# A change to a kernel

A Trainium2 kernel in Tile for eight cores. Each change is traced through the code before it is run; then its result is given, and at the end why.

## The inputs

From the reference program:

~~~python
D_MODEL = 1024
BATCH = 1
SEQ = 1024
DEPTH = 1
N_META = 16
EPS = 1e-6
MLA_HEADS = 8
Q_LORA_RANK = 384
KV_LORA_RANK = 256
QK_NOPE_DIM = 128
QK_ROPE_DIM = 64
V_HEAD_DIM = 128
MLA_WIDTH = MLA_HEADS * V_HEAD_DIM
ROPE_THETA = 10000.0
Q_BLOCK = 128
HGRN_KEY_DIM = 128
HGRN_HEADS = D_MODEL // HGRN_KEY_DIM
HGRN_VAL_DIM = D_MODEL // HGRN_HEADS
HGRN_K_WIDTH = HGRN_HEADS * HGRN_KEY_DIM
HGRN_V_WIDTH = HGRN_HEADS * HGRN_VAL_DIM
CHUNK = 64
SUB_CHUNK = 16
N_SUB = CHUNK // SUB_CHUNK
HGRN_PAD = CHUNK - N_META
D_FF = -(-8 * D_MODEL // (3 * 256)) * 256
IN_SIZES = [Q_LORA_RANK, KV_LORA_RANK, QK_ROPE_DIM,
            HGRN_K_WIDTH, HGRN_K_WIDTH, HGRN_K_WIDTH, HGRN_V_WIDTH, HGRN_V_WIDTH,
            D_MODEL, D_MODEL]
IN_WIDTH = int(sum(IN_SIZES))
IN_SPLIT = [int(v) for v in np.cumsum(IN_SIZES)[:-1]]
kernel_name = "hybrid_mla_hgrn2_gated_encoder"
_drawn_inputs = setup_float32
def setup_float32(seed: int = 0) -> dict:
    key = jax.random.key(0)
    ks = jax.random.split(key, 20)
    f32 = jnp.float32
    nrm = lambda k, shape, fan_in: jax.random.normal(k, shape, f32) * fan_in ** -0.5
    gain = lambda k, shape: 1.0 + 0.02 * jax.random.normal(k, shape, f32)
    return {
        "x": jax.random.normal(ks[0], (BATCH, SEQ, D_MODEL), f32),
        "meta_tokens": jax.random.normal(ks[1], (N_META, D_MODEL), f32),
        "g_mix_pre": gain(ks[2], (DEPTH, D_MODEL)),
        "w_in": nrm(ks[3], (DEPTH, D_MODEL, IN_WIDTH), D_MODEL),
        "g_cq": gain(ks[4], (DEPTH, Q_LORA_RANK)),
        "g_ckv": gain(ks[5], (DEPTH, KV_LORA_RANK)),
        "w_uq": nrm(ks[6], (DEPTH, Q_LORA_RANK, MLA_HEADS * (QK_NOPE_DIM + QK_ROPE_DIM)), Q_LORA_RANK),
        "w_ukv": nrm(ks[7], (DEPTH, KV_LORA_RANK, MLA_HEADS * (QK_NOPE_DIM + V_HEAD_DIM)), KV_LORA_RANK),
        "lb_logits": 0.1 * jax.random.normal(ks[8], (DEPTH + 1, 2, HGRN_K_WIDTH), f32),
        "g_hgrn": gain(ks[9], (DEPTH, HGRN_VAL_DIM)),
        "w_o": nrm(ks[10], (DEPTH, D_MODEL, D_MODEL), D_MODEL),
        "g_mix_post": gain(ks[11], (DEPTH, D_MODEL)),
        "g_ffn_pre": gain(ks[12], (DEPTH, D_MODEL)),
        "w_gate": nrm(ks[13], (DEPTH, D_MODEL, D_FF), D_MODEL),
        "w_up": nrm(ks[14], (DEPTH, D_MODEL, D_FF), D_MODEL),
        "w_down": nrm(ks[15], (DEPTH, D_FF, D_MODEL), D_FF),
        "g_ffn_post": gain(ks[16], (DEPTH, D_MODEL)),
    }
def setup_float32(seed=0):
    import zlib
    import numpy as np
    out = dict(_drawn_inputs(seed))
    spreads = {}
    factors = {'meta_tokens': 2.798,
     'g_cq': 8.0,
     'g_ckv': 8.0,
     'lb_logits': 22.475,
     'g_hgrn': 25.128,
     'g_mix_post': 3.428,
     'g_ffn_pre': 3.474,
     'g_ffn_post': 17.473}
    for name, (base, spread) in spreads.items():
        noise = np.random.default_rng([zlib.crc32(name.encode()), seed]).standard_normal(out[name].shape)
        drawn = base * np.exp(spread * noise) if base else spread * noise
        out[name] = __import__('jax').numpy.asarray(drawn.astype(out[name].dtype))
    for name, factor in factors.items():
        out[name] = (out[name] * factor).astype(out[name].dtype)
    return out
def setup_inputs():
    return {k: jnp.asarray(v).astype(jnp.bfloat16) for k, v in setup_float32(0).items()}
~~~

## The kernel

This version passes the check below. Parts that the changes do not touch are left out, as marked.

~~~python
import numpy as np
import concourse.bass as bass
from concourse import mybir
from concourse.kernels.custom_comms.mesh import (
    tile_mesh_allgather_device,
    tile_mesh_alltoall_device,
)
from concourse.libnrt import (
    PhysicalAddress,
    get_dma_mask_from_physical,
    logical_to_physical_core_id,
)
BF = mybir.dt.bfloat16
F32 = mybir.dt.float32
U8 = mybir.dt.uint8
HF = mybir.dt.float16
AF = mybir.ActivationFunctionType
OP = mybir.AluOpType
AX = mybir.AxisListType
GROUPS = [list(range(8))]
L, T, M = 1040, 1024, 16
D = 1024
DFF = 2816
EPS = 1e-6
NJ = 8
SCALE = 192.0 ** -0.5
ALL = ("core_a", "core_b", "hbm")
def input_shard_spec():
    return {"w_uq": (None, None, ALL), "w_ukv": (None, None, ALL), "lb_logits": (None, None, ALL)}
def _tables():
    inv = 10000.0 ** (-np.arange(0, 64, 2, dtype=np.float32) / 64)
    ang = np.arange(L, dtype=np.float32)[:, None] * inv[None, :].astype(np.float32)
    cos, sin = np.cos(ang).T, np.sin(ang).T
    return np.concatenate([cos, cos, -sin, sin], axis=0).astype(np.float32)
def _bytes(shape, dt):
    n = int(np.prod(shape[1:])) * {BF: 2, HF: 2, F32: 4, U8: 1}[dt]
    return (n + 31) // 32 * 32
class Region:
    def __init__(self, pool, base, limit, name):
        self.pool, self.off, self.end, self.name = pool, base, base + limit, name
    def __call__(self, name, shape, dt):
        n = _bytes(shape, dt)
        assert self.off + n <= self.end, (self.name, name, self.off + n - self.end)
        t = self.pool.tile(list(shape), dt, name=name, tag=name, offset=self.off)
        self.off += n
        return t
def kernel(tc, ins, outs):
    nc = tc.nc
    V, S, G, PE, SY = nc.vector, nc.scalar, nc.gpsimd, nc.tensor, nc.sync
# ... lines 50 to 62 left out
    same = (sidx // 32) == (tidx // 32)
    mf = np.tile((same & (sidx <= tidx)).astype(np.uint8), (1, 4))
    mb = np.tile((same & (sidx >= tidx)).astype(np.uint8), (1, 4))
    mask_d = nc.inline_tensor(np.concatenate([mf, mb], axis=1), name="mask_tab")
    with tc.sbuf_pool(name="ar", bufs=1) as pool, tc.psum_pool(name="ps", bufs=1) as psp:
        E0, E_N = 0, 63488
# ... lines 69 to 71 left out
        RE = Region(pool, E0, E_N, "E")
        RH = Region(pool, H0, H_N, "H")
        RR = Region(pool, R0, R_N, "R")
        RC = Region(pool, C0, 212800 - C0, "C")
        turn = {"big": 0, "sml": 0}
        def bank(name, shape, dt, b):
            return psp.tile(list(shape), dt, name=name, tag=name, offset=2048 * b)
        def big(name):
            turn["big"] += 1
            return bank(name, [128, 1024], F32, 2 * (turn["big"] % 3))
        def sml(name, shape, dt):
            turn["sml"] += 1
            return bank(name, shape, dt, 6 + turn["sml"] % 2)
        xt = [None] * NJ
        def load_x(eng, j, n):
            t = RE("x%d" % j, [128, n, 1024], BF)
            eng.dma_start(t[:], x[j * 128:(j + n) * 128, :].rearrange("(b p) d -> p b d", p=128))
            for i in range(n):
                xt[j + i] = t[:, i, :]
        ident = RC("ident", [128, 128], BF)
# ... lines 92 to 108 left out
        def load_head(s):
            SY.dma_start(wh[:, :, s * 128:(s + 1) * 128], w7[:, :, s, bass.ds(pid * 128, 128)])
# ... lines 111 to 135 left out
        wo = RC("wo", [128, 8, 1024], BF)
        SY.dma_start(wo[:], ins["w_o"][0].rearrange("(k p) c -> p k c", p=128))
        hown = RC("hown", [128, 1024], BF)
        SY.dma_start(hown[:], x[bass.ds(pid * 128, 128), :])
        gpost = RC("gpost", [128, 1024], BF)
        SY.dma_start(gpost[:], ins["g_mix_post"][0].partition_broadcast(128))
        gpost2 = RC("gpost2", [128, 1024], BF)
# ... lines 143 to 145 left out
        def load_wg(k):
            wg[k] = pool.tile([128, DFF], BF, name="wg%d" % k, tag="wg%d" % k, offset=E0 + 2 * DFF * k)
            SY.dma_start(wg[k][:], wgs[:, k, :])
# ... lines 149 to 157 left out
        mhalf = RC("mhalf", [128, 8], F32)
# ... lines 159 to 162 left out
        def after(b, a):
            tc.add_manual_dep(b.ins, a.ins.name, nosync, reason="order")
            return b
        def rstd(o, i, eps):
            p, n = o.shape[0], o.shape[1]
            V.tensor_scalar(o, i, eps, None, OP.add)
            G.tensor_tensor(o, o, mhalf[0:p, 0:n], OP.pow)
        junk = RH("junk", [128, 1024], BF)
        junkv = pool.tile([128, 1024], BF, name="junkv", tag="junkv", offset=RH.off + 8256)
# ... lines 172 to 177 left out
        tiles = [(xt[j], 128, M + 128 * j) for j in range(8)] + [(meta_x[:], 16, 0)]
        tps = {}
        def nsq(idx, eng):
            src = tiles[idx][0]
            if eng is S:
                S.activation(junk[:], src, AF.Square, accum_out=ssx[:, idx:idx + 1])
            else:
                V.scalar_tensor_tensor(junkv[:], src, 1.0, src, OP.mult, OP.mult, accum_out=ssx[:, idx:idx + 1])
            G.tensor_scalar(rsx[:, idx:idx + 1], ssx[:, idx:idx + 1], D * EPS, None, OP.add)
            rs_last[0] = G.tensor_tensor(rsx[:, idx:idx + 1], rsx[:, idx:idx + 1], mhalf[:, 0:1], OP.pow)
        rs_last = [None]
        def ntr(idx):
            src, np_, col = tiles[idx]
            dg = dg_[idx % 3]
            V.tensor_scalar(dg[:, 0:np_], identh[:, 0:np_], rsx[:, idx:idx + 1], 32.0, OP.mult, OP.mult)
            tp = big("tp%d" % idx)[:].rearrange("p (k t) -> p k t", k=8)
            for k in range(8):
                PE.matmul(tp[:, k, 0:np_], src[:, k * 128:(k + 1) * 128], dg[:, 0:np_], start=True, stop=True)
            tps[idx] = tp
        def nev(idx, ks=7):
            src, np_, col = tiles[idx]
            tp = tps[idx]
            V.tensor_tensor(hnT[:, 0:ks, col:col + np_], tp[:, 0:ks, 0:np_], gmb[:, 0:ks, :].broadcast_to([128, ks, np_]), OP.mult)
            for k in range(ks, 8):
                S.activation(hnT[:, k, col:col + np_], tp[:, k, 0:np_], AF.Copy, scale=gmix[:, k:k + 1])
# ... lines 203 to 205 left out
        def lb_ops():
            V.tensor_tensor(lbd[:, 0:2], gmix[:, 8:10], gmix[:, 10:12], OP.subtract)
            V.tensor_tensor(lbd[:, 2:4], gmix[:, 10:12], gmix[:, 8:10], OP.subtract)
            S.activation(lb[:], lbd[:], AF.Sigmoid)
            V.tensor_scalar(noml[:], lb[:, 2:4], -1.0, None, OP.mult)
        def proj_m():
            pm = sml("pm", [128, 16], F32)
            for k in range(8):
                PE.matmul(pm[:], wh[:, k, 128:256], hnT[:, k, 0:M], start=(k == 0), stop=(k == 7))
            return lambda: S.activation(sg[0][:, 0:M], pm[:], AF.Sigmoid)
# ... lines 216 to 218 left out
        bm = RH("bm", [128, 16], F32)
        et_ = [RH("et%d" % i, [128, T], BF) for i in range(3)]
        def late(nm):
            o, shp = {"kq1": (wc_off, [128, T]), "th": (wc_off + 2048, [128, 8, 384]), "g1": (wc_off + 8192, [128, 8, 128])}[nm]
            return pool.tile(shp, BF, name="l_" + nm, tag="l_" + nm, offset=E0 + o)
        kk_ = [RR("k0", [128, L], BF), RR("k1", [128, T], BF)]
        qT = RR("qT", [128, T], BF)
        def proj_f(d, h):
            ps = sml("pf%d%d" % (d, h), [128, 512], F32)
            for k in range(8):
                PE.matmul(ps[:], wh[:, k, (1 + d) * 128:(2 + d) * 128], hnT[:, k, M + h * 512:M + (h + 1) * 512],
                          start=(k == 0), stop=(k == 7))
            o = (M if d == 0 else 0) + h * 512
            return lambda: S.activation(sg[d][:, o:o + 512], ps[:], AF.Sigmoid)
        ET = mybir.EngineType
        with tc.manual_schedule(engines={ET.PE, ET.Activation, ET.DVE, ET.Pool}):
            nsq(0, S)
            nsq(1, V)
# ... lines 237 to 275 left out
        for d in range(2):
            V.tensor_scalar(kk_[d][:], sg[d][:], noml[:, d:d + 1], lb[:, 2 + d:3 + d], OP.mult, OP.add)
        for d in range(2):
            ln_last = after(S.activation(sg[d][:], sg[d][:], AF.Ln, scale=lb[:, 2 + d:3 + d], bias=lb[:, d:d + 1]), sig_last)
# ... lines 280 to 282 left out
        after(G.tensor_copy(wuq[:, :, 224:256], wuq[:, :, 128:160]), pow_last)
        g2_ps = sml("g2_ps", [128, 14], BF)
        PE.transpose(g2_ps[:, 0:13], vec2[:, :], ident[0:13, 0:13])
        gc = RC("gc", [128, 5], F32)
        V.tensor_scalar(gc[:, 0:3], g2_ps[:, 0:3], float(384.0 ** 0.5), None, OP.mult)
        V.tensor_scalar(gc[:, 3:5], g2_ps[:, 3:5], 16.0, None, OP.mult)
        gffT = RC("gffT", [128, 8], F32)
        V.tensor_copy(gffT[:], g2_ps[:, 5:13])
        hT = RR("hT", [128, 8, 144], HF)
        V.tensor_copy(hT[:, :, 0:128], hnT[:, :, bass.ds(pid * 128 + M, 128)])
        V.tensor_copy(hT[:, :, 128:144], hnT[:, :, 0:M])
        pc = big("pc")
        pcs = [pc[:, 0:144], pc[:, 144:288], pc[:, 288:432], pc[:, 512:656], pc[:, 656:800], pc[:, 800:944]]
        for c in range(6):
            for k in range(8):
                PE.matmul(pcs[c], wc[:, k, c * 128:(c + 1) * 128], hT[:, k, :], start=(k == 0), stop=(k == 7))
        sqc = RR("sqc", [128, 5, 144], BF)
        S.activation(sqc[:, 0:3, :], pc[:, 0:432].rearrange("p (c t) -> p c t", c=3), AF.Square)
        S.activation(sqc[:, 3:5, :], pc[:, 512:800].rearrange("p (c t) -> p c t", c=2), AF.Square)
        ssc = sml("ssc", [128, 2, 144], F32)
        for c in range(3):
            PE.matmul(ssc[:, 0, :], ones[:], sqc[:, c, :], start=(c == 0), stop=(c == 2))
# ... lines 305 to 308 left out
        epc = RC("epc", [128, 2], F32)
        G.memset(epc[:, 0:1], 384 * EPS)
        G.memset(epc[:, 1:2], 256 * EPS)
        for i in range(2):
            ln_last = S.activation(lnc[:, i, :], ssc[:, i, :], AF.Ln, bias=epc[:, i:i + 1])
# ... lines 314 to 319 left out
        for c in range(5):
            r = rsc[:, 0 if c < 3 else 1, :]
            V.scalar_tensor_tensor(mine[:, c, :], pcs[c][:, 0:128], gc[:, c:c + 1], r[:, 0:128], OP.mult, OP.mult)
            if c >= 3:
                V.scalar_tensor_tensor(cmz[:, c - 3, 0:16], pcs[c][:, 128:144], gc[:, c:c + 1], r[:, 128:144], OP.mult, OP.mult)
        rkp = RR("rkp", [128, 144], HF)
        V.tensor_tensor(rkp[:], pcs[5], rk[:], OP.mult)
        pkr = sml("pkr", [128, 144], F32)
        PE.matmul(pkr[:], foldT[:], rkp[:], start=True, stop=True)
        V.tensor_copy(mine[:, 5, :], pkr[:, 0:128])
        V.tensor_copy(krT[:, 0:16], pkr[:, 128:144])
        every = RR("every", [128, 8, 768], HF)
        tile_mesh_allgather_device(tc, every[:], mine[:].rearrange("p c t -> p (c t)"), "R p f -> S p R f", replica_groups=GROUPS)
        pq = big("pq")
        sq_ = late("kq1")
        for h in range(2):
            sl = slice(h * 512, (h + 1) * 512)
            for k in range(8):
                PE.matmul(pq[:, sl], wh[:, k, 0:128], hnT[:, k, M + h * 512:M + (h + 1) * 512], start=(k == 0), stop=(k == 7))
            after(S.activation(sq_[:, sl], pq[:, sl], AF.Tanh, scale=0.5), exp0)
            V.scalar_tensor_tensor(qT[:, sl], sq_[:, sl], 1.0, pq[:, sl], OP.add, OP.mult)
        vT = RR("vT", [128, 8, 128], BF)
        vm = RC("vm", [128, 128], BF)
        th = late("th")
        Gt = RC("Gt", [128, 8, 128], BF)
        tga = RC("tga", [128, 8, 128], BF)
        pvm = sml("pvm", [128, 128], F32)
        for k in range(8):
            PE.matmul(pvm[:], hnT[:, k, 0:128], wh[:, k, 384:512], start=(k == 0), stop=(k == 7))
        V.tensor_copy(vm[:], pvm[:])
        g1 = late("g1")
        def gates(jp):
            ps = big("pg%d" % jp)
            for jj in range(2):
                j = 2 * jp + jj
                p5 = ps[:, jj * 512:(jj + 1) * 512]
                for k in range(8):
                    PE.matmul(p5, hnT[:, k, M + 128 * j:M + 128 * (j + 1)], wh[:, k, 384:896],
                              start=(k == 0), stop=(k == 7))
            p3 = ps[:].rearrange("p (j c) -> p j c", j=2)
            sl = slice(2 * jp, 2 * jp + 2)
            S.activation(vT[:, sl, :], p3[:, :, 0:128], AF.Copy)
            after(S.activation(th[:, sl, :], p3[:, :, 128:512], AF.Tanh, scale=0.5), exp0)
            V.scalar_tensor_tensor(g1[:, sl, :], th[:, sl, 0:128], 1.0, p3[:, :, 128:256], OP.add, OP.mult)
        rst1 = rst[:, :]
        V.tensor_tensor_scan(b_[0][:], rst1, sg[0][:, M:L], 0.0, OP.mult, OP.add)
        V.tensor_tensor_scan(b_[1][:, ::-1], rst1, sg[1][:, ::-1], 0.0, OP.mult, OP.add)
        V.tensor_tensor_scan(bm[:], ones[:, 0:16], sg[0][:, 0:M], 0.0, OP.mult, OP.add)
        dm = RH("dm", [128, 16], F32)
        V.tensor_scalar(dm[:], bm[:], -1.0, bm[:, 15:16], OP.mult, OP.add)
        em = RH("em", [128, 16], BF)
        after(S.activation(em[:], dm[:], AF.Exp), exp0)
        ksm = RC("ksm", [128, 128], BF)
        G.memset(ksm[:], 0.0)
        V.tensor_tensor(ksm[:, 0:M], em[:], kk_[0][:, 0:M], OP.mult)
        dt_ = [pool.tile([128, T], F32, name="dt%d" % i, tag="dt%d" % i, offset=sg_off[i]) for i in range(2)]
        cnt = [0, 0]
        def dtmp():
            cnt[0] += 1
            return dt_[cnt[0] % 2]
        def etmp():
            cnt[1] += 1
            return et_[cnt[1] % 3]
        def v4(t):
            return t[:].rearrange("p (n b c) -> p n b c", b=4, c=32)
        def v3(t):
            return t[:].rearrange("p (m c) -> p m c", c=32)
        Asb, kstT, qI, Sbf = [], [], [], []
        Abuf = [RH("A%d" % d, [128, 8, 128], BF) for d in range(2)]
        ktbuf = [RH("kstT%d" % d, [128, 8, 128], BF) for d in range(2)]
        qibuf = [RH("qI%d" % d, [128, T], BF) for d in range(2)]
        shoff = {}
        def SH(nm, d):
            if nm not in shoff:
                shoff[nm] = RH.off
                RH.off += 2048
                assert RH.off <= RH.end
            return pool.tile([128, T], BF, name="%s%d" % (nm, d), tag="%s%d" % (nm, d), offset=shoff[nm])
        dec = []
        def hgrn_dir(d):
            b, k, q = b_[d], kk_[d], qT
            ko = M if d == 0 else 0
            kv = k[:, ko:ko + T]
            mid = 15 if d == 0 else 16
            end = 31 if d == 0 else 0
            order = [0, 1, 2, 3] if d == 0 else [3, 2, 1, 0]
            dr = dtmp()
            V.tensor_tensor(v3(dr), v3(b), v3(b)[:, :, mid:mid + 1].broadcast_to([128, 32, 32]), OP.subtract)
# ... lines 408 to 415 left out
            if d == 0:
                V.tensor_tensor(v4(dp)[:, :, 1:4, :], v4(b)[:, :, 1:4, :], v4(b)[:, :, 0:3, 31:32].broadcast_to([128, 8, 3, 32]), OP.subtract)
                V.tensor_copy(v4(dp)[:, :, 0, :], v4(b)[:, :, 0, :])
            else:
                V.tensor_tensor(v4(dp)[:, :, 0:3, :], v4(b)[:, :, 0:3, :], v4(b)[:, :, 1:4, 0:1].broadcast_to([128, 8, 3, 32]), OP.subtract)
                V.tensor_copy(v4(dp)[:, :, 3, :], v4(b)[:, :, 3, :])
            eP = etmp()
            after(S.activation(eP[:], dp[:], AF.Exp), exp0)
            Db = RH("Db%d" % d, [128, 8, 4], F32)
            after(S.activation(Db[:], v4(dp)[:, :, :, end], AF.Exp), exp0)
            qP = SH("qP", d)
# ... lines 427 to 433 left out
            r0, r1, r2, r3 = order
            Nm = RH("Nm%d" % d, [128, 8, 4], F32)
            Mm = RH("Mm%d" % d, [128, 8, 4], F32)
            Km = RH("Km%d" % d, [128, 8, 4], F32)
            G.memset(Nm[:], 1.0)
            G.memset(Mm[:], 1.0)
# ... lines 440 to 442 left out
            G.tensor_tensor(Nm[:, :, r3], Nm[:, :, r2], Db[:, :, r2], OP.mult)
            dc = RH("dec%d" % d, [128, 8], F32)
            G.tensor_tensor(dc[:], Nm[:, :, r3], Db[:, :, r3], OP.mult)
            dec.append(dc)
            G.tensor_copy(Mm[:, :, r2], Db[:, :, r3])
            G.tensor_tensor(Mm[:, :, r1], Db[:, :, r3], Db[:, :, r2], OP.mult)
# ... lines 449 to 451 left out
            def mulb(eng, o, i, m):
                eng.tensor_tensor(v4(o), v4(i), m[:, :, :].unsqueeze(3).broadcast_to([128, 8, 4, 32]), OP.mult)
# ... lines 454 to 457 left out
            mulb(V, kst, ks, Mm)
            lo = slice(0, 2) if d == 0 else slice(2, 4)
            hi = slice(2, 4) if d == 0 else slice(0, 2)
            kq = SH("kq", d)
            V.tensor_tensor(v4(kq)[:, :, lo, :], v4(ks)[:, :, lo, :], Km[:, :, lo].unsqueeze(3).broadcast_to([128, 8, 2, 32]), OP.mult)
            V.tensor_tensor(v4(kq)[:, :, hi, :], v4(qP)[:, :, hi, :], Km[:, :, hi].unsqueeze(3).broadcast_to([128, 8, 2, 32]), OP.mult)
            A = Abuf[d]
            G.memset(A[:], 0.0)
            for half in range(2):
                pl1 = sml("pl1_%d%d" % (d, half), [128, 4, 128], F32)
                pl2 = sml("pl2_%d%d" % (d, half), [128, 4, 64], F32)
                for n4 in range(4):
                    n = half * 4 + n4
                    c = slice(n * 128, (n + 1) * 128)
                    PE.matmul(pl1[:, n4, :], ks[:, c], qP[:, c], start=True, stop=True)
                for n4 in range(4):
                    n = half * 4 + n4
                    c = slice(n * 128, (n + 1) * 128)
                    hc = slice(n * 128 + 64, n * 128 + 128) if d == 0 else slice(n * 128, n * 128 + 64)
                    PE.matmul(pl2[:, n4, :], kq[:, c], kq[:, hc], start=True, stop=True)
                hs = slice(half * 4, half * 4 + 4)
                if d == 0:
                    S.copy(A[0:64, hs, 64:128], pl2[0:64, :, :])
                    S.copy(A[0:32, hs, 32:64], pl1[0:32, :, 32:64])
                    S.copy(A[64:96, hs, 96:128], pl1[64:96, :, 96:128])
                else:
                    S.copy(A[64:128, hs, 0:64], pl2[64:128, :, :])
                    S.copy(A[32:64, hs, 0:32], pl1[32:64, :, 0:32])
                    S.copy(A[96:128, hs, 64:96], pl1[96:128, :, 64:96])
                pd = sml("pd%d%d" % (d, half), [128, 4, 128], F32)
                for n4 in range(4):
                    n = half * 4 + n4
                    c = slice(n * 128, (n + 1) * 128)
                    PE.matmul(pd[:, n4, :], kd[:, c], qd[:, c], start=True, stop=True)
                V.copy_predicated(A[:, hs, :], masks[:, d * 512:(d + 1) * 512].rearrange("p (n c) -> p n c", n=4), pd[:])
            Asb.append(A)
            kt = ktbuf[d]
            tp = sml("ktp%d" % d, [128, 8, 128], BF)
            for n in range(8):
                PE.transpose(tp[:, n, :], kst[:, n * 128:(n + 1) * 128], ident[:])
            S.copy(kt[:], tp[:])
            kstT.append(kt)
        gates(0)
        hgrn_dir(0)
        gates(1)
        gates(2)
        hgrn_dir(1)
        gates(3)
        qn = RR("qn", [128, T], HF)
        qr = RR("qr", [128, T], HF)
        rqp = RR("rqp", [128, T], HF)
        knT = RR("knT", [128, L], HF)
        pq2 = big("pq2")
        for h in range(2):
            for k in range(3):
                mv = every[:, 4 * h:4 * h + 4, k * 128:(k + 1) * 128]
                PE.matmul(pq2[:, h * 512:(h + 1) * 512], wuq[:, k, 128:256], mv, start=(k == 0), stop=(k == 2))
        V.tensor_tensor(rqp[:], pq2[:], rq[:], OP.mult)
        pk = big("pk")
        for h in range(2):
            for k in range(2):
                mv = every[:, 4 * h:4 * h + 4, 384 + k * 128:384 + (k + 1) * 128]
                PE.matmul(pk[:, h * 512:(h + 1) * 512], wukv[:, k, 0:128], mv, start=(k == 0), stop=(k == 1))
        S.copy(knT[:, M:L], pk[:])
        pq1 = big("pq1")
        for h in range(2):
            for k in range(3):
                mv = every[:, 4 * h:4 * h + 4, k * 128:(k + 1) * 128]
                PE.matmul(pq1[:, h * 512:(h + 1) * 512], wuq[:, k, 0:128], mv, start=(k == 0), stop=(k == 2))
        S.copy(qn[:], pq1[:])
        pqr = big("pqr")
        for h in range(2):
            PE.matmul(pqr[:, h * 512:(h + 1) * 512], foldT[:], rqp[:, h * 512:(h + 1) * 512], start=True, stop=True)
        S.copy(qr[:, :], pqr[:])
        vv = RC("vv", [128, 9, 130], BF)
        G.memset(vv[:, :, 128:130], 1.0)
        G.memset(vv[:, 8, 128:130], 0.0)
        G.memset(vv[0:M, 8, 128:130], 1.0)
        pmeta = big("pmeta")
        pkm = pmeta[:, 0:16]
        for k in range(2):
            PE.matmul(pkm, wukv[:, k, 0:128], cmz[:, k, 0:16], start=(k == 0), stop=(k == 1))
        V.tensor_copy(knT[:, 0:M], pkm)
        pv2 = pmeta[:, 512:640]
        for k in range(2):
            PE.matmul(pv2, cmz[:, k, :], wukv[:, k, 128:256], start=(k == 0), stop=(k == 1))
        V.tensor_copy(vv[:, 8, 0:128], pv2)
        V.tensor_copy(krT[:, M:L].rearrange("p (r t) -> p r t", r=8), every[:, :, 640:768])
        pv = big("pv")
        for n in range(8):
            for k in range(2):
                PE.matmul(pv[:, n * 128:(n + 1) * 128], every[:, n, 384 + k * 128:384 + (k + 1) * 128], wukv[:, k, 128:256],
                          start=(k == 0), stop=(k == 1))
        S.copy(vv[:, 0:8, 0:128], pv[:].rearrange("p (n c) -> p n c", n=8))
        mx = RC("mx", [128, 8], F32)
        nb = RC("nb", [128, 8], F32)
        rsm = RC("rsm", [128, 8], F32)
        St = [RC("St%d" % d, [128, 128], F32) for d in range(2)]
        Sbf = [RC("Sb%d" % d, [128, 8, 128], BF) for d in range(2)]
        tpm = bank("tpm", [128, 128], BF, 6)
        PE.transpose(tpm[:], ksm[:], ident[:])
        kmT = RH("kmT", [128, 128], BF)
        V.tensor_copy(kmT[:], tpm[:])
        pu = [bank("pu%d" % d, [128, 8, 128], F32, 4 + 2 * d) for d in range(2)]
        PE.matmul(pu[0][:, 7, :], kmT[:], vm[:], start=True, stop=True)
        for n in range(7):
            PE.matmul(pu[0][:, n, :], kstT[0][:, n, :], vT[:, n, :], start=True, stop=True)
        for n in range(7, 0, -1):
            PE.matmul(pu[1][:, n, :], kstT[1][:, n, :], vT[:, n, :], start=True, stop=True)
        def states():
            V.tensor_copy(St[0][:], pu[0][:, 7, :])
            V.tensor_copy(St[1][:], pu[1][:, 7, :])
            for i in range(7):
                G.tensor_copy(Sbf[0][:, i, :], St[0][:])
                V.scalar_tensor_tensor(St[0][:], St[0][:], dec[0][:, i:i + 1], pu[0][:, i, :], OP.mult, OP.add)
                G.tensor_copy(Sbf[1][:, 6 - i, :], St[1][:])
                if i < 6:
                    V.scalar_tensor_tensor(St[1][:], St[1][:], dec[1][:, 6 - i:7 - i], pu[1][:, 6 - i, :], OP.mult, OP.add)
            G.tensor_copy(Sbf[0][:, 7, :], St[0][:])
        states()
        psm = big("psm")[:, 0:128].rearrange("p (j m) -> p j m", j=8)
        for j in range(8):
            c = slice(j * 128, (j + 1) * 128)
            PE.matmul(psm[:, j, :], qn[:, c], knT[:, 0:M], start=True, stop=False)
            PE.matmul(psm[:, j, :], qr[:, c], krT[:, 0:M], start=False, stop=True)
        sm_ = RC("sm_", [128, 8, 16], F32)
        V.tensor_copy(sm_[:], psm)
        mxm = RC("mxm", [128, 8], F32)
        V.tensor_reduce(mxm[:], sm_[:], AX.X, OP.max)
        ghs = RC("ghs", [128, 128], BF)
        V.tensor_scalar(ghs[:], ghg[:], 0.25 * float(128.0 ** 0.5), None, OP.mult)
        V.scalar_tensor_tensor(g1[:], th[:, :, 256:384], 1.0, g1[:], OP.add, OP.mult)
        V.tensor_tensor(Gt[:], g1[:], ghs[:].unsqueeze(1).broadcast_to([128, 8, 128]), OP.mult)
        V.tensor_scalar(tga[:], th[:, :, 128:256], 0.5, 0.5, OP.mult, OP.add)
        G.tensor_scalar(gpost[:], gpost[:], 32.0, None, OP.mult)
        G.tensor_scalar(gpost2[:], gpost2[:], 32.0, None, OP.mult)
        AT = Region(pool, E0 + 45056, E_N - 45056, "AT")
        Pb = [AT("P%d" % i, [128, 9 * 128], BF) for i in range(3)]
# ... lines 596 to 601 left out
        osq = RC("osq", [128, 8, 128], BF)
        rr = RC("rr", [128, 8, 128], BF)
        sso = RC("sso", [128, 8], F32)
        rso = RC("rso", [128, 8], F32)
        mixT = RC("mixT", [128, 8, 128], BF)
        sps, tqs, poms, PTs, mas = {}, {}, {}, {}, {}
        def scores(j):
            c = slice(j * 128, (j + 1) * 128)
            ps = bank("s_%d" % j, [128, 1024], F32, 2 * (j % 2))
            for h in range(2):
                kc = slice(M + h * 512, M + (h + 1) * 512)
                PE.matmul(ps[:, h * 512:(h + 1) * 512], qn[:, c], knT[:, kc], start=True, stop=False)
                PE.matmul(ps[:, h * 512:(h + 1) * 512], qr[:, c], krT[:, kc], start=False, stop=True)
            V.tensor_reduce(mx[:, j:j + 1], ps[:], AX.X, OP.max)
            V.tensor_scalar(nb[:, j:j + 1], mx[:, j:j + 1], mxm[:, j:j + 1], -SCALE, OP.max, OP.mult)
            sps[j] = ps
        def exps(j):
            P = Pb[j % 3]
            S.activation(P[:, 0:T], sps[j][:], AF.Exp, scale=SCALE, bias=nb[:, j:j + 1])
            S.activation(P[:, T:L], sm_[:, j, :], AF.Exp, scale=SCALE, bias=nb[:, j:j + 1])
        def transp(j):
            P = Pb[j % 3]
            tq = bank("tq%d" % j, [128, 8, 128], BF, 4 + j % 2)
            pom = bank("pom%d" % j, [128, 512], F32, 6 + j % 2)
            mt = pom[:, 256:320].bitcast(BF)
            for n in range(9):
                PE.transpose(tq[:, n, :] if n < 8 else mt, P[:, n * 128:(n + 1) * 128], ident[:])
            tqs[j], poms[j] = (tq, mt), pom
        def evac(j):
            tq, mt = tqs[j]
            PT = pool.tile([128, 9, 128], BF, name="PT%d" % j, tag="PT%d" % j, offset=Tb[j % 3])
            S.copy(PT[:, 0:5, :], tq[:, 0:5, :])
            V.tensor_copy(PT[:, 5:8, :], tq[:, 5:8, :])
            V.tensor_copy(PT[:, 8, :], mt)
            PTs[j] = PT
        def pvmul(j):
            po = poms[j][:, 0:130]
            for n in range(9):
                PE.matmul(po, PTs[j][:, n, :], vv[:, n, :], start=(n == 0), stop=(n == 8))
            V.reciprocal(rsm[:, j:j + 1], po[:, 128:129])
            ma = pool.tile([128, 128], BF, name="ma%d" % j, tag="ma%d" % j, offset=mab + 256 * j)
            V.scalar_tensor_tensor(ma[:], po[:, 0:128], rsm[:, j:j + 1], tga[:, j, :], OP.mult, OP.mult)
            (V if j == 7 else G).tensor_tensor(ma[:], ma[:], rr[:, j, :], OP.add)
            mas[j] = ma
        def hgrn_out(g):
            po_ = bank("po_%d" % g, [128, 4, 128], F32, 6 + g)
            for m in range(4):
                n = 4 * g + m
                c = slice(n * 128, (n + 1) * 128)
                o = po_[:, m, :]
                PE.matmul(o, Asb[0][:, n, :], vT[:, n, :], start=True, stop=False)
                PE.matmul(o, Asb[1][:, n, :], vT[:, n, :], start=False, stop=False)
                if n < 7:
                    PE.matmul(o, qI[1][:, c], Sbf[1][:, n, :], start=False, stop=False)
                PE.matmul(o, qI[0][:, c], Sbf[0][:, n, :], start=False, stop=True)
            S.copy(osb[:, 4 * g:4 * g + 4, :], po_[:])
        def hgrn_norm():
            G.tensor_tensor(osq[:], osb[:], osb[:], OP.mult)
            V.tensor_reduce(sso[:], osq[:], AX.X, OP.add)
            G.tensor_scalar(rso[:], sso[:], 4 * 128 * EPS, None, OP.add)
            G.tensor_tensor(rso[:], rso[:], mhalf[:], OP.pow)
            G.tensor_tensor(rr[:], osb[:], Gt[:], OP.mult)
            G.tensor_tensor(rr[:], rr[:], rso[:].unsqueeze(2).broadcast_to([128, 8, 128]), OP.mult)
        with tc.manual_schedule(engines={ET.PE, ET.Activation, ET.DVE, ET.Pool}):
            scores(0)
            exps(0)
            scores(1)
            exps(1)
            for g in range(2):
                hgrn_out(g)
            for j in range(8):
                if j < 6:
                    scores(j + 2)
                transp(j)
                evac(j)
                if j < 6:
                    exps(j + 2)
                if j == 0:
                    hgrn_norm()
                else:
                    pvmul(j - 1)
            ptm = bank("ptm", [128, 8, 128], BF, 0)
            for j in range(7):
                PE.transpose(ptm[:, j, :], mas[j][:], ident[:])
            S.copy(mixT[:, 0:7, :], ptm[:, 0:7, :])
            pvmul(7)
            pt7 = bank("pt7", [128, 128], BF, 2)
            PE.transpose(pt7[:], mas[7][:], ident[:])
            V.tensor_copy(mixT[:, 7, :], pt7[:])
        mixR = RC("mixR", [128, 8, 128], BF)
        tile_mesh_alltoall_device(tc, mixR[:], mixT[:], replica_groups=GROUPS)
        wu = pool.tile([128, 8, DFF], BF, name="wu", tag="wu", offset=H0)
        wd = pool.tile([128, 22, 1024], BF, name="wd", tag="wd", offset=R0)
        wus = ins["w_up"][0].rearrange("(k p) c -> p k c", p=128)
        wds = ins["w_down"][0].rearrange("(k p) c -> p k c", p=128)
        fch = [(i * 512, min(512, DFF - i * 512)) for i in range(6)]
        for k in range(3, 8):
            load_wg(k)
        for k in range(0, 8, 2):
            SY.dma_start(wu[:, k:k + 2, :], wus[:, k:k + 2, :])
        G.tensor_copy(wd[:, 0:22, 0:1], mixR[:, 0, 0:22].unsqueeze(2))
        for k in range(0, 22, 4):
            e = min(22, k + 4)
            SY.dma_start(wd[:, k:e, :], wds[:, k:e, :])
        H2 = Region(pool, E0 + 45056, E_N - 45056, "H2")
        def j2(i):
            return pool.tile([128, 1024], BF, name="j2_%d" % i, tag="j2_%d" % i, offset=h2t_end)
        h2t_end = H2.off + 4096 + 2048 + 2048
        py = big("py")
        st = RC("st", [128, 12], F32)
        t1 = H2("t1", [128, 1024], F32)
        h2b = H2("h2b", [128, 1024], BF)
        h2T = H2("h2T", [128, 8, 128], BF)
        def norm_stats(ps, o, jk):
            S.activation(jk[:, 0:512], ps[:, 0:512], AF.Square, accum_out=st[:, o + 1:o + 2])
            G.tensor_scalar(st[:, o + 2:o + 3], st[:, o + 1:o + 2], D * EPS, None, OP.add)
            S.activation(jk[:, 512:1024], ps[:, 512:1024], AF.Square, accum_out=st[:, o + 3:o + 4])
            V.tensor_tensor(st[:, o:o + 1], st[:, o + 3:o + 4], st[:, o + 2:o + 3], OP.add)
            G.tensor_tensor(st[:, o:o + 1], st[:, o:o + 1], mhalf[:, 0:1], OP.pow)
        for h in range(2):
            for k in range(8):
                PE.matmul(py[:, h * 512:(h + 1) * 512], mixR[:, k, :], wo[:, k, h * 512:(h + 1) * 512], start=(k == 0), stop=(k == 7))
        norm_stats(py, 0, j2(0))
        pt = sml("pt", [128, 8, 128], BF)
        for h in range(2):
            c = slice(h * 512, (h + 1) * 512)
            V.scalar_tensor_tensor(t1[:, c], py[:, c], st[:, 0:1], gpost[:, c], OP.mult, OP.mult)
            V.tensor_tensor(h2b[:, c], t1[:, c], hown[:, c], OP.add)
            for k in range(4 * h, 4 * h + 4):
                PE.transpose(pt[:, k, :], h2b[:, k * 128:(k + 1) * 128], ident[:])
        for h in range(2):
            k = slice(4 * h, 4 * h + 4)
            V.tensor_tensor(h2T[:, k, :], pt[:, k, :], gffT[:, k].unsqueeze(2).broadcast_to([128, 4, 128]), OP.mult)
        S.activation(j2(1)[:], h2b[:], AF.Square, accum_out=st[:, 5:6])
        rstd(st[:, 4:5], st[:, 5:6], D * EPS)
        V.tensor_scalar(st[:, 4:5], st[:, 4:5], 32.0, None, OP.mult)
        G.tensor_tensor(t1[:], t1[:], hown[:], OP.add)
        h2 = t1
        ffT = H2("ffT", [128, 22, 128], BF)
        ffs = {}
        def ff_T(i):
            fn = fch[i][1]
            nt = fn // 128
            ptf = sml("ptf%d" % i, [128, 4, 128], BF)
            for u in range(nt):
                PE.transpose(ptf[:, u, :], ffs[i][:, u * 128:(u + 1) * 128], ident[:])
            V.tensor_copy(ffT[:, 4 * i:4 * i + nt, :], ptf[:, 0:nt, :])
        for i, (f0, fn) in enumerate(fch):
            pgu = big("pgu%d" % i)
            for k in range(8):
                PE.matmul(pgu[:, 0:fn], h2T[:, k, :], wg[k][:, f0:f0 + fn], start=(k == 0), stop=(k == 7))
            for k in range(8):
                PE.matmul(pgu[:, 512:512 + fn], h2T[:, k, :], wu[:, k, f0:f0 + fn], start=(k == 0), stop=(k == 7))
            sl = pool.tile([128, 512], BF, name="sil%d" % i, tag="sil%d" % i, offset=H2.off + 2048 * (i % 2))
            S.activation(sl[:, 0:fn], pgu[:, 0:fn], AF.Silu, scale=st[:, 4:5])
            ff = pool.tile([128, 512], BF, name="ff%d" % i, tag="ff%d" % i, offset=H2.off + 2048 * (i % 2) + 1024)
            V.scalar_tensor_tensor(ff[:, 0:fn], pgu[:, 512:512 + fn], st[:, 4:5], sl[:, 0:fn], OP.mult, OP.mult)
            ffs[i] = ff
            if i:
                ff_T(i - 1)
        acc = big("acc")
        for h in range(2):
            for f in range(22):
                if h == 0 and f == 12:
                    ff_T(5)
                PE.matmul(acc[:, h * 512:(h + 1) * 512], ffT[:, f, :], wd[:, f, h * 512:(h + 1) * 512],
                          start=(f == 0), stop=(f == 21))
        norm_stats(acc, 8, j2(2))
        NP = 4
        W = 1024 // NP
        t2 = pool.tile([128, 1024], F32, name="t2", tag="t2", offset=E0 + 2048)
        ob = [pool.tile([128, W], BF, name="ob%d" % h, tag="ob%d" % h, offset=E0 + 2 * W * h) for h in range(NP)]
        oall = [pool.tile([128, 8, W], BF, name="oall%d" % h, tag="oall%d" % h, offset=wo_off + 16 * W * h) for h in range(NP)]
        for h in range(NP):
            c = slice(h * W, (h + 1) * W)
            V.scalar_tensor_tensor(t2[:, c], acc[:, c], st[:, 8:9], gpost2[:, c], OP.mult, OP.mult)
            V.tensor_tensor(ob[h][:], t2[:, c], h2[:, c], OP.add)
        print("SBUF left", {r.name: r.end - r.off for r in (RE, RH, RR, RC, H2)})
        with tc.collective(replica_groups=GROUPS, shared_outs=[o[:] for o in oall], sems=NP) as cc:
            for arm in tc.SwitchCoreId([mybir.EngineType.Pool], n=128):
                r = arm.logical % 8
                base = arm.logical - r
                phys = [logical_to_physical_core_id(base + q, arm.node_id_4) for q in range(8)]
                masks_ = [get_dma_mask_from_physical(phys[q], phys[0]) for q in range(8)]
                if r == 0:
                    cc.wait_entry_barrier(synchronizes=[o[:] for o in oall])
                    for h in range(NP):
                        cc.wait_inc(cc.sems[h], sum(m.bit_count() for m in masks_[1:]), acquire=[oall[h][:]])
                else:
                    pa = PhysicalAddress.from_phys(phys[0], node_id=arm.node_id_4)
                    for h in range(NP):
                        cc.remote_dma(oall[h][:, r, :], ob[h][:], remote_sem=cc.sems[h], pid=pa.pnc,
                                      routing_id=pa.rid, dma_engine_mask=masks_[r])
        with tc.If(pid == 0):
            o4 = out[0].rearrange("(r p) (h f) -> p r h f", p=128, h=NP)
            for h in range(NP):
                S.dma_start(o4[:, 0, h, :], ob[h][:])
                SY.dma_start(o4[:, 1:8, h, :], oall[h][:, 1:8, :])
~~~

## The check

Each version is built for the chip and then run in the instruction-level simulator with its race detector on. The run must end, and the outputs must be finite and agree with the reference within bounds. A version can fail by a data race, a semaphore race, a deadlock, NaN or inf, wrong values, a read of memory that it has not written, or a refusal by the build. The simulator fills memory that was never written with NaN and refuses most reads of bytes that still belong to an earlier tile. Tile gives a tile its slot at its first write; tiles of one tag take their slots in the order in which the code first writes them, while other ready work may be reordered; a deadlock over slots is found when the kernel is built.

## Change 1, to the kernel above

~~~diff
--- before.py
+++ after.py
@@ -503,6 +503,21 @@
         gates(2)
         hgrn_dir(1)
         gates(3)
+        St = [RC("St%d" % d, [128, 128], F32) for d in range(2)]
+        Sbf = [RC("Sb%d" % d, [128, 8, 128], BF) for d in range(2)]
+        tpm = sml("tpm", [128, 128], BF)
+        PE.transpose(tpm[:], ksm[:], ident[:])
+        kmT = RH("kmT", [128, 128], BF)
+        V.tensor_copy(kmT[:], tpm[:])
+        pu0 = big("pu0")[:].rearrange("p (n c) -> p n c", n=8)
+        PE.matmul(pu0[:, 7, :], kmT[:], vm[:], start=True, stop=True)
+        for n in range(7):
+            PE.matmul(pu0[:, n, :], kstT[0][:, n, :], vT[:, n, :], start=True, stop=True)
+        V.tensor_copy(St[0][:], pu0[:, 7, :])
+        G.tensor_copy(Sbf[0][:, 0, :], St[0][:])
+        for i in range(7):
+            V.scalar_tensor_tensor(St[(i + 1) % 2][:], St[i % 2][:], dec[0][:, i:i + 1], pu0[:, i, :], OP.mult, OP.add)
+            G.tensor_copy(Sbf[0][:, i + 1, :], St[(i + 1) % 2][:])
         qn = RR("qn", [128, T], HF)
         qr = RR("qr", [128, T], HF)
         rqp = RR("rqp", [128, T], HF)
@@ -552,29 +567,15 @@
         mx = RC("mx", [128, 8], F32)
         nb = RC("nb", [128, 8], F32)
         rsm = RC("rsm", [128, 8], F32)
-        St = [RC("St%d" % d, [128, 128], F32) for d in range(2)]
-        Sbf = [RC("Sb%d" % d, [128, 8, 128], BF) for d in range(2)]
-        tpm = bank("tpm", [128, 128], BF, 6)
-        PE.transpose(tpm[:], ksm[:], ident[:])
-        kmT = RH("kmT", [128, 128], BF)
-        V.tensor_copy(kmT[:], tpm[:])
-        pu = [bank("pu%d" % d, [128, 8, 128], F32, 4 + 2 * d) for d in range(2)]
-        PE.matmul(pu[0][:, 7, :], kmT[:], vm[:], start=True, stop=True)
-        for n in range(7):
-            PE.matmul(pu[0][:, n, :], kstT[0][:, n, :], vT[:, n, :], start=True, stop=True)
+        pu1 = bank("pu1", [128, 8, 128], F32, 6)
         for n in range(7, 0, -1):
-            PE.matmul(pu[1][:, n, :], kstT[1][:, n, :], vT[:, n, :], start=True, stop=True)
-        def states():
-            V.tensor_copy(St[0][:], pu[0][:, 7, :])
-            V.tensor_copy(St[1][:], pu[1][:, 7, :])
-            for i in range(7):
-                G.tensor_copy(Sbf[0][:, i, :], St[0][:])
-                V.scalar_tensor_tensor(St[0][:], St[0][:], dec[0][:, i:i + 1], pu[0][:, i, :], OP.mult, OP.add)
-                G.tensor_copy(Sbf[1][:, 6 - i, :], St[1][:])
-                if i < 6:
-                    V.scalar_tensor_tensor(St[1][:], St[1][:], dec[1][:, 6 - i:7 - i], pu[1][:, 6 - i, :], OP.mult, OP.add)
-            G.tensor_copy(Sbf[0][:, 7, :], St[0][:])
-        states()
+            PE.matmul(pu1[:, n, :], kstT[1][:, n, :], vT[:, n, :], start=True, stop=True)
+        def bwd_states():
+            V.tensor_copy(St[0][:], pu1[:, 7, :])
+            G.tensor_copy(Sbf[1][:, 6, :], St[0][:])
+            for i in range(1, 7):
+                V.scalar_tensor_tensor(St[i % 2][:], St[(i + 1) % 2][:], dec[1][:, 7 - i:8 - i], pu1[:, 7 - i, :], OP.mult, OP.add)
+                G.tensor_copy(Sbf[1][:, 6 - i, :], St[i % 2][:])
         psm = big("psm")[:, 0:128].rearrange("p (j m) -> p j m", j=8)
         for j in range(8):
             c = slice(j * 128, (j + 1) * 128)
@@ -641,7 +642,7 @@
             V.reciprocal(rsm[:, j:j + 1], po[:, 128:129])
             ma = pool.tile([128, 128], BF, name="ma%d" % j, tag="ma%d" % j, offset=mab + 256 * j)
             V.scalar_tensor_tensor(ma[:], po[:, 0:128], rsm[:, j:j + 1], tga[:, j, :], OP.mult, OP.mult)
-            (V if j == 7 else G).tensor_tensor(ma[:], ma[:], rr[:, j, :], OP.add)
+            (V if j >= 6 else G).tensor_tensor(ma[:], ma[:], rr[:, j, :], OP.add)
             mas[j] = ma
         def hgrn_out(g):
             po_ = bank("po_%d" % g, [128, 4, 128], F32, 6 + g)
@@ -665,6 +666,7 @@
         with tc.manual_schedule(engines={ET.PE, ET.Activation, ET.DVE, ET.Pool}):
             scores(0)
             exps(0)
+            bwd_states()
             scores(1)
             exps(1)
             for g in range(2):
@@ -676,18 +678,25 @@
                 evac(j)
                 if j < 6:
                     exps(j + 2)
-                if j == 0:
+                if j == 1:
                     hgrn_norm()
-                else:
+                if j:
                     pvmul(j - 1)
             ptm = bank("ptm", [128, 8, 128], BF, 0)
-            for j in range(7):
+            dum = bank("dum", [128, 512], F32, 1)
+            def warm_up(n, rhs):
+                for _ in range(n):
+                    PE.matmul(dum[:], ident[:], rhs, start=True, stop=True)
+            for j in range(6):
                 PE.transpose(ptm[:, j, :], mas[j][:], ident[:])
+            pvmul(7)
+            warm_up(3, wo[:, 0, 0:512])
+            PE.transpose(ptm[:, 6, :], mas[6][:], ident[:])
             S.copy(mixT[:, 0:7, :], ptm[:, 0:7, :])
-            pvmul(7)
             pt7 = bank("pt7", [128, 128], BF, 2)
             PE.transpose(pt7[:], mas[7][:], ident[:])
             V.tensor_copy(mixT[:, 7, :], pt7[:])
+            warm_up(6, wo[:, 0, 0:512])
         mixR = RC("mixR", [128, 8, 128], BF)
         tile_mesh_alltoall_device(tc, mixR[:], mixT[:], replica_groups=GROUPS)
         wu = pool.tile([128, 8, DFF], BF, name="wu", tag="wu", offset=H0)
@@ -712,30 +721,41 @@
         t1 = H2("t1", [128, 1024], F32)
         h2b = H2("h2b", [128, 1024], BF)
         h2T = H2("h2T", [128, 8, 128], BF)
-        def norm_stats(ps, o, jk):
-            S.activation(jk[:, 0:512], ps[:, 0:512], AF.Square, accum_out=st[:, o + 1:o + 2])
-            G.tensor_scalar(st[:, o + 2:o + 3], st[:, o + 1:o + 2], D * EPS, None, OP.add)
-            S.activation(jk[:, 512:1024], ps[:, 512:1024], AF.Square, accum_out=st[:, o + 3:o + 4])
-            V.tensor_tensor(st[:, o:o + 1], st[:, o + 3:o + 4], st[:, o + 2:o + 3], OP.add)
-            G.tensor_tensor(st[:, o:o + 1], st[:, o:o + 1], mhalf[:, 0:1], OP.pow)
+        def stats(ps, o, jk, h):
+            c = slice(h * 512, (h + 1) * 512)
+            S.activation(jk[:, c], ps[:, c], AF.Square, accum_out=st[:, o + 1 + h:o + 2 + h])
+            if h == 0:
+                G.tensor_scalar(st[:, o + 1:o + 2], st[:, o + 1:o + 2], D * EPS, None, OP.add)
+            else:
+                G.tensor_tensor(st[:, o:o + 1], st[:, o + 1:o + 2], st[:, o + 2:o + 3], OP.add)
+                G.tensor_tensor(st[:, o:o + 1], st[:, o:o + 1], mhalf[:, 0:1], OP.pow)
+        HC = [slice(0, 512), slice(512, 1024)]
+        pt = bank("pt", [128, 8, 128], BF, 6)
+        dum2 = bank("dum2", [128, 512], F32, 7)
+        def warm_up2(n):
+            for _ in range(n):
+                PE.matmul(dum2[:], ident[:], wo[:, 0, 0:512], start=True, stop=True)
+        man = tc.manual_schedule(engines={ET.PE, ET.Activation, ET.DVE, ET.Pool})
+        man.__enter__()
         for h in range(2):
             for k in range(8):
-                PE.matmul(py[:, h * 512:(h + 1) * 512], mixR[:, k, :], wo[:, k, h * 512:(h + 1) * 512], start=(k == 0), stop=(k == 7))
-        norm_stats(py, 0, j2(0))
-        pt = sml("pt", [128, 8, 128], BF)
+                PE.matmul(py[:, HC[h]], mixR[:, k, :], wo[:, k, HC[h]], start=(k == 0), stop=(k == 7))
+            stats(py, 0, j2(0), h)
+            V.tensor_tensor(t1[:, HC[h]], py[:, HC[h]], gpost[:, HC[h]], OP.mult)
+        warm_up2(9)
         for h in range(2):
-            c = slice(h * 512, (h + 1) * 512)
-            V.scalar_tensor_tensor(t1[:, c], py[:, c], st[:, 0:1], gpost[:, c], OP.mult, OP.mult)
-            V.tensor_tensor(h2b[:, c], t1[:, c], hown[:, c], OP.add)
+            V.scalar_tensor_tensor(h2b[:, HC[h]], t1[:, HC[h]], st[:, 0:1], hown[:, HC[h]], OP.mult, OP.add)
             for k in range(4 * h, 4 * h + 4):
                 PE.transpose(pt[:, k, :], h2b[:, k * 128:(k + 1) * 128], ident[:])
+            warm_up2(2)
+        S.activation(j2(1)[:], h2b[:], AF.Square, accum_out=st[:, 5:6])
         for h in range(2):
             k = slice(4 * h, 4 * h + 4)
             V.tensor_tensor(h2T[:, k, :], pt[:, k, :], gffT[:, k].unsqueeze(2).broadcast_to([128, 4, 128]), OP.mult)
-        S.activation(j2(1)[:], h2b[:], AF.Square, accum_out=st[:, 5:6])
-        rstd(st[:, 4:5], st[:, 5:6], D * EPS)
-        V.tensor_scalar(st[:, 4:5], st[:, 4:5], 32.0, None, OP.mult)
-        G.tensor_tensor(t1[:], t1[:], hown[:], OP.add)
+        G.tensor_scalar(st[:, 4:5], st[:, 5:6], D * EPS, None, OP.add)
+        G.tensor_tensor(st[:, 4:5], st[:, 4:5], mhalf[:, 0:1], OP.pow)
+        G.tensor_scalar(st[:, 4:5], st[:, 4:5], 32.0, None, OP.mult)
+        V.scalar_tensor_tensor(t1[:], t1[:], st[:, 0:1], hown[:], OP.mult, OP.add)
         h2 = t1
         ffT = H2("ffT", [128, 22, 128], BF)
         ffs = {}
@@ -760,22 +780,22 @@
             if i:
                 ff_T(i - 1)
         acc = big("acc")
+        t2 = pool.tile([128, 1024], F32, name="t2", tag="t2", offset=E0 + 2048)
         for h in range(2):
             for f in range(22):
                 if h == 0 and f == 12:
                     ff_T(5)
-                PE.matmul(acc[:, h * 512:(h + 1) * 512], ffT[:, f, :], wd[:, f, h * 512:(h + 1) * 512],
-                          start=(f == 0), stop=(f == 21))
-        norm_stats(acc, 8, j2(2))
+                PE.matmul(acc[:, HC[h]], ffT[:, f, :], wd[:, f, HC[h]], start=(f == 0), stop=(f == 21))
+            stats(acc, 8, j2(2), h)
+            V.tensor_tensor(t2[:, HC[h]], acc[:, HC[h]], gpost2[:, HC[h]], OP.mult)
         NP = 4
         W = 1024 // NP
-        t2 = pool.tile([128, 1024], F32, name="t2", tag="t2", offset=E0 + 2048)
-        ob = [pool.tile([128, W], BF, name="ob%d" % h, tag="ob%d" % h, offset=E0 + 2 * W * h) for h in range(NP)]
+        ob = [pool.tile([128, W], BF, name="ob%d" % h, tag="ob%d" % h, offset=E0 + 8192 + 2 * W * h) for h in range(NP)]
         oall = [pool.tile([128, 8, W], BF, name="oall%d" % h, tag="oall%d" % h, offset=wo_off + 16 * W * h) for h in range(NP)]
         for h in range(NP):
             c = slice(h * W, (h + 1) * W)
-            V.scalar_tensor_tensor(t2[:, c], acc[:, c], st[:, 8:9], gpost2[:, c], OP.mult, OP.mult)
-            V.tensor_tensor(ob[h][:], t2[:, c], h2[:, c], OP.add)
+            V.scalar_tensor_tensor(ob[h][:], t2[:, c], st[:, 8:9], h2[:, c], OP.mult, OP.add)
+        man.__exit__(None, None, None)
         print("SBUF left", {r.name: r.end - r.off for r in (RE, RH, RR, RC, H2)})
         with tc.collective(replica_groups=GROUPS, shared_outs=[o[:] for o in oall], sems=NP) as cc:
             for arm in tc.SwitchCoreId([mybir.EngineType.Pool], n=128):
~~~

### Trace

1. Hunks in order.
 - H1: St, Sbf (RC), `tpm = sml(...)`, kmT (RH) and the forward chain move to just after `gates(3)`. `pu0 = big("pu0")` replaces fixed banks 4-5, and St becomes a ping-pong pair.
 - H2: `pu1` alone on banks 6-7, with `bwd_states()` reading it.
 - H3: the `ma` add runs on V for j>=6.
 - H4: `bwd_states()` is called between `exps(0)` and `scores(1)`.
 - H5: `hgrn_norm` moves to j==1. `dum` goes on bank 1, and pvmul(7) comes before the transpose of mas[6].
 - H6: `stats` runs per half, pt is on bank 6 and dum2 on bank 7. A third manual_schedule is entered by hand, and t1 is formed before the rstd.
 - H7: the acc loop calls stats per half, t2 is written inside the loop, and ob moves to E0+8192.

2. Forward chain, H1. Trip start: `V.tensor_copy(St[0][:], pu0[:, 7, :])`, Sbf[0][0]=St[0]. i=0: St[1]=St[0]*dec[0][0]+pu0[0], Sbf[0][1]=St[1]. i=3: St[0]=St[1]*dec[0][3]+pu0[3], Sbf[0][4]=St[0]. i=6: St[1]=St[0]*dec[0][6]+pu0[6], Sbf[0][7]=St[1]. The old code copied St[0] into Sbf[0][i] before update i and into index 7 at the end. The values are equal. dec[0] and kstT[0] come from hgrn_dir(0), vT from gates(0..3), and ksm and vm from earlier lines, so every operand has a writer above.

3. Could V overwrite a state that Pool is still copying? i=1 writes St[0], which Pool read for Sbf[0][0]. That is a cross-engine write after read on a tracked tile, and Tile makes the semaphore. The ping-pong gives Pool one extra trip.

4. Bank and space check of H1. pu0 is 1024 F32 = 4096 B, two banks, and each [128,128] F32 output is 512 B inside one bank. tpm is 256 B. RC and RH receive the same tiles as before, only earlier, so the totals do not grow.
 Does the new `big` call close a slot cycle? The order is pq, pg0, pg1, pg2, pg3, pu0, pq2 over three slots, so pu0 shares a slot with pg1. pu0's first matmul needs only kmT and vm, while its later ones need vT, which gates(1) fills. If pu0 took its slot before pg1, pg1 would wait for pu0 and pu0 for vT. pg1 needs hnT and wh, and its slot's previous holder is pc, consumed before the allgather. kmT needs ksm, which needs `V.tensor_tensor_scan(bm...)`, an Exp ordered after exp0, a multiply, a transpose and a copy. pg1 is also written earlier in the code, so its first write likely comes first. A small risk stays.

5. Backward chain, H2/H4. Start: St[0]=pu1[7], Sbf[1][6]=St[0]. i=1: St[1]=St[0]*dec[1][6:7]+pu1[6], Sbf[1][5]. i=3: St[1]=St[0]*dec[1][4:5]+pu1[4], Sbf[1][3]. i=6: St[0]=St[1]*dec[1][1:2]+pu1[1], Sbf[1][0]. The old updates used dec[1][6-i] with pu[1][6-i] for i=0..5, which are the same pairs. pu1[0] is neither written nor read. Sbf[1][7] is also unwritten, and `if n < 7` keeps it unread.

6. Does pu1 on banks 6-7 block the manual block? PE order there is scores(0), scores(1), hgrn_out(0). po_0 takes bank 6 and waits for pu1's release, which needs the V chain of bwd_states. V runs scores(0)'s reduce, then that chain, and Pool only copies. Neither waits for po_0. s_0 and s_1 lie on banks 0-3. The wait ends.

7. H5, norm at j==1. Trip j=0: scores(2), transp(0), evac(0), exps(2), nothing more. Trip j=1: scores(3), transp(1), evac(1), exps(3), hgrn_norm, pvmul(0). rr is written before pvmul(0) reads `rr[:, j, :]`. pom0 (bank 6) is read by pvmul(0) in trip 1, and pom2 needs bank 6 in trip 2, after it. osb's copies come before the loop. Last trip j=7: transp(7), evac(7), pvmul(6). The V add for j=6 has SBUF operands in the same layout, so it is legal.

8. Tail of H5. mas[0..5] are transposed into ptm (bank 0), then pvmul(7), three dum matmuls (bank 1), then mas[6]. s_6 held banks 0-1 and is released by exps(6); s_7 held 2-3. dum is [128,512] F32 = 2048 B, exactly one bank, with BF operands ident and wo, both loaded. `S.copy(mixT[:, 0:7, :], ...)` follows all seven transposes. Nothing reads dum.

9. H6 columns. o=0: h=0 writes st[1] and adds D*EPS in place; h=1 writes st[2], then st[0]=st[1]+st[2], then pow. o=8 uses 9, 10, 8 of 12. st[4] and st[5] serve the second norm. Each is written before it is read, and Pool touches SBUF only.
 Algebra: h2b = (py*gpost)*st0+hown, as before. Afterwards `V.scalar_tensor_tensor(t1[:], t1[:], st[:, 0:1], hown[:], ...)` makes h2; h2b's reads of the old t1 come before it on V. One PSUM input at most per V instruction.

10. pt and dum2. pt is 2048 B in bank 6, dum2 2048 B in bank 7, so the dummy matmuls and V's reads of pt touch different banks. The later ptf tiles rotate over 6/7 and wait for those releases. PE runs pgu0, pgu1, ff_T(0), pgu2, and so on. pgu3 reuses pgu0's banks, freed by V's ff0, and ff2 overlays ff0, read by ff_T(0) before pgu2. No cycle appears.

11. H7 overlays. wg_k lies at E0+5632k. t2 is E0+2048..6144, in wg0 and wg1; ob is E0+8192..10240, in wg1. Their last readers are pgu5's matmuls, ahead of acc on PE. t2 and ob no longer lie near each other. oall covers wo, whose last reader is warm_up2.

12. j2(2). h2t_end is H2.off+8192, taken before t1 (4096), h2b (2048) and h2T (2048), so ffT starts exactly there, and j2_2 covers ffT chunks 0..7. Formerly the Square came after all 44 acc matmuls. Now `stats(acc, 8, j2(2), h)` at h=0 writes it while h=1 still reads `ffT[:, f, :]` for f=0..7. Are those chunks destroyed?

13. Tile gives j2_2 its bytes at its first write, and ffT is released only after all its accessors, the h=1 matmuls included. So ACT's h=0 Square waits for PE's h=1. Does PE wait for ACT? The h=1 matmuls read ffT and wd and write acc's second bank, while ACT and V read the first bank at h=0. ffT's last writer is the V copy of ff_T(5), placed before t2's writes. PE therefore finishes, ffT is released, and the Square runs late. The graph is acyclic; the overlap costs time, not values. A cycle would need the manual block to hold one order across engines rather than one per engine, and the printed lines do not settle that.

14. j2(2) is called again at h=1 under the same tag. The second tile waits for the first, whose only accessor is the h=0 Square. j2(0) called twice works likewise. Each call writes only its own half, and nothing reads the tiles.

15. Final values: t2=acc*gpost2, then ob = t2*st[8]+h2, the same product reassociated in F32. man closes before the collective, and no DMA lies inside it. ob and oall keep their names for the sends. Part of hgrn_dir is left out; the changed lines use only its dec and kstT.

16. Weighing. The arithmetic, indices, banks and sizes agree. The riskiest access is j2_2 over the live ffT, closed by the release that waits for the h=1 `PE.matmul(acc[:, HC[h]], ...)`, which depends on nothing from ACT. What remains is a slot deadlock at the build if the manual order spans engines, and less so the pu0/pg1 slot. A pass is the likelier forecast.

Verdict before the run: it passes the check (chance of passing: 64 in 100).

### Result

The version deadlocked.

~~~text
concourse.bass_interp.DeadlockException: Deadlock detected!
Tile j2_2_1622 (needed by I-1623, InstActivation from kernel.py::726) is waiting for a slot of tag 'j2_2' (without tag= or offset=, a tile's tag is its name) of pool 'ar' (bufs=1); live tiles on the bytes of that tag's free slots: ffT_1437.
If tiles on the same bytes must be live at the same time, give one of them other bytes, for example with offset= or a larger ring window.
Core 0, ins I-1624, InstTensorScalarPtr from kernel.py::728 deadlocked waiting for instruction I-1623, InstActivation from kernel.py::726 to complete in instruction I-1624
Core 0, ins I-1625, InstTensorTensor from kernel.py::790 deadlocked waiting for instruction I-1623, InstActivation from kernel.py::726 to complete in instruction I-1625
Core 0, ins I-1626, InstMatmult from kernel.py::788 deadlocked waiting for instruction I-1625, InstTensorTensor from kernel.py::790 to complete in instruction I-1626
Core 0, ins I-1627, InstMatmult from kernel.py::788 deadlocked waiting for instruction I-1625, InstTensorTensor from kernel.py::790 to complete in instruction I-1627
Core 0, ins I-1627, InstMatmult from kernel.py::788 deadlocked waiting for instruction I-1626, InstMatmult from kernel.py::788 to start in instruction I-1627
Core 0, ins I-1628, InstMatmult from kernel.py::788 deadlocked waiting for instruction I-1627, InstMatmult from kernel.py::788 to start in instruction I-1628
Core 0, ins I-1630, InstMatmult from kernel.py::788 deadlocked waiting 
~~~

## Trying a fix

The message, cut at its end, shows a ring. `stats(acc, 8, j2(2), h)` at h=0 issues the Square I-1623, which writes j2_2_1622 at `h2t_end`, H2's start plus 8192, where ffT_1437 begins; the slot needs all readers of ffT done. I-1625, the h=0 `t2` multiply, waits for I-1623. I-1626 and I-1627, the first h=1 acc matmuls, wait for I-1625, and those queued behind them read ffT. Step 13 saw the overlay but assumed that nothing held h=1. Calling `stats` inside the acc loop set it off; formerly the Square followed all 44 matmuls. The repair can supply scratch bytes free before h=1. E0+12288..14336 lies in wg2, last read by pgu5, clear of t2 and ob. Delaying `stats` would undo the change. j2(0) and j2(1) precede ffT's first write and can stay.

~~~diff
--- before.py
+++ after.py
@@ -782,4 +782,5 @@
         acc = big("acc")
         t2 = pool.tile([128, 1024], F32, name="t2", tag="t2", offset=E0 + 2048)
+        jacc = pool.tile([128, 1024], BF, name="jacc", tag="jacc", offset=E0 + 12288)
         for h in range(2):
             for f in range(22):
@@ -787,5 +788,5 @@
                     ff_T(5)
                 PE.matmul(acc[:, HC[h]], ffT[:, f, :], wd[:, f, HC[h]], start=(f == 0), stop=(f == 21))
-            stats(acc, 8, j2(2), h)
+            stats(acc, 8, jacc, h)
             V.tensor_tensor(t2[:, HC[h]], acc[:, HC[h]], gpost2[:, HC[h]], OP.mult)
         NP = 4
~~~

The h=0 Square then waits only for the h=0 acc matmuls and wg2's release, both ahead of the h=1 matmuls on PE, so the ring opens even if those matmuls wait for the V multiply. The 2048 bytes end at E0+14336, before wg2's end at E0+16896. One tile serves both halves, written in disjoint columns by ACT. Remaining risk lies in a fault that the deadlock hid, such as a race in the warm-up matmuls or the closing collective. Chance of passing: 87 in 100.

The patched version passed the check.

The run confirms that moving the scratch tile off `ffT`'s bytes removes the deadlock; the patched version was not run on a chip. It does not show why the h=1 matmuls wait for V. The patch cures the fault and adds no wait behind later matmuls: the Squares stay in the `acc` loop, no part of the change is given up, and the bytes come from `wg[2]`, already read by then.

## Why change 1 failed

The deciding rule, that a tile gets its bytes only once the earlier tile there is released, comes from the check's text and the message. V's wait for the Square is likely the ordering of two engines on one PSUM bank. The source of the matmuls' wait for V is not named. Before the change, `norm_stats(acc, 8, j2(2))` came after every reader of `ffT`, so the release could not depend on it.

On a chip. The build stops while the instructions are being ordered, so no program exists and nothing reaches a chip.

The trace in hindsight. Step 12 found the overlay with the right bytes. Step 13 went wrong in its conclusion: from "The h=1 matmuls read ffT and wd and write acc's second bank, while ACT and V read the first bank at h=0" it drew "PE therefore finishes" and "The graph is acyclic". That assumed that disjoint halves of `acc` leave PE free of V.

The printed loop puts `V.tensor_tensor(t2[:, HC[h]], acc[:, HC[h]], ...)` on the same bank as the Square, and both before the h=1 matmuls into the same tile. With V waiting for the Square, one wait from PE back to either of the pair suffices for a ring. The step named only a cross-engine manual order as a possible source of such a wait, and took the separate banks as enough to rule out one through `acc`. Step 16's claim that the matmul "depends on nothing from ACT" falls with it.

Step 4's secondary worry, `pu0` sharing banks with `pg1`, is unchanged in the patched version, where it did not deadlock.

To carry over. When an evacuation moves inside a matmul loop, check whether its scratch tile lies on bytes of an operand that later trips still read. If so, look for any wait from those trips back to the evacuation, including through a shared PSUM tile whose halves lie in different banks.
